# A change to a kernel

A Trainium2 kernel in Tile. Each change is traced through the code before it is run; then its result is given, and at the end why.

## The inputs

From the reference program:

~~~python
D_MODEL = 1024
BATCH = 1
SEQ = 1024
DEPTH = 1
N_META = 16
GRID_W = 64
HEAD_DIM = 128
N_Q_HEADS = 8
N_KV_HEADS = 2
Q_GROUP = N_Q_HEADS // N_KV_HEADS
Q_WIDTH = N_Q_HEADS * HEAD_DIM
KV_WIDTH = N_KV_HEADS * HEAD_DIM
RNN_WIDTH = D_MODEL
RNN_BLOCKS = 8
RNN_BLOCK = RNN_WIDTH // RNN_BLOCKS
CONV_W = 4
CONV_PAD_L = CONV_W // 2
CONV_PAD_R = CONV_W - 1 - CONV_PAD_L
RG_C = 8.0
ROPE_THETA = 10000.0
ROPE_AXIS_DIM = HEAD_DIM // 2
ROPE_PAIRS = ROPE_AXIS_DIM // 2
Q_BLOCK = 128
D_FF = ((8 * D_MODEL + 3 * 256 - 1) // (3 * 256)) * 256
IN_WIDTH = Q_WIDTH + 2 * KV_WIDTH + 2 * RNN_WIDTH + 2 * D_MODEL
EPS = 1e-6
kernel_name = 'hybrid_rglru_axial_gqa_encoder_block'
_drawn_inputs = setup_inputs
def setup_inputs(seed: int = 0) -> dict:
    key = jax.random.key(seed)
    ks = jax.random.split(key, 20)
    f32 = jnp.float32
    def nrm(k, shape, fan_in):
        return jax.random.normal(k, shape, f32) * (fan_in ** -0.5)
    x = jax.random.normal(ks[0], (BATCH, SEQ, D_MODEL), f32)
    meta_tokens = jax.random.normal(ks[1], (N_META, D_MODEL), f32)
    norm1_g = 1.0 + 0.05 * jax.random.normal(ks[2], (DEPTH, D_MODEL), f32)
    w_in = nrm(ks[3], (DEPTH, D_MODEL, IN_WIDTH), D_MODEL)
    conv_w = nrm(ks[4], (DEPTH, CONV_W, RNN_WIDTH), CONV_W)
    conv_b = 0.02 * jax.random.normal(ks[5], (DEPTH, RNN_WIDTH), f32)
    rg_wa = nrm(ks[6], (DEPTH, 2, RNN_BLOCKS, RNN_BLOCK, RNN_BLOCK), RNN_BLOCK)
    rg_ba = 0.02 * jax.random.normal(ks[7], (DEPTH, 2, RNN_WIDTH), f32)
    rg_wx = nrm(ks[8], (DEPTH, 2, RNN_BLOCKS, RNN_BLOCK, RNN_BLOCK), RNN_BLOCK)
    rg_bx = 0.02 * jax.random.normal(ks[9], (DEPTH, 2, RNN_WIDTH), f32)
    a_c = jax.random.uniform(ks[10], (DEPTH, 2, RNN_WIDTH), f32, 0.9, 0.999)
    s = a_c ** (1.0 / RG_C)
    rg_lambda = jnp.log(s) - jnp.log1p(-s)
    q_norm_g = 1.0 + 0.05 * jax.random.normal(ks[11], (DEPTH, HEAD_DIM), f32)
    k_norm_g = 1.0 + 0.05 * jax.random.normal(ks[12], (DEPTH, HEAD_DIM), f32)
    w_out = nrm(ks[13], (DEPTH, D_MODEL, D_MODEL), D_MODEL)
    norm2_g = 1.0 + 0.05 * jax.random.normal(ks[14], (DEPTH, D_MODEL), f32)
    w_ffn_in = nrm(ks[15], (DEPTH, D_MODEL, 2 * D_FF), D_MODEL)
    w_ffn_out = nrm(ks[16], (DEPTH, D_FF, D_MODEL), D_FF)
    return {'x': x, 'meta_tokens': meta_tokens, 'norm1_g': norm1_g, 'w_in': w_in,
            'conv_w': conv_w, 'conv_b': conv_b, 'rg_wa': rg_wa, 'rg_ba': rg_ba,
            'rg_wx': rg_wx, 'rg_bx': rg_bx, 'rg_lambda': rg_lambda,
            'q_norm_g': q_norm_g, 'k_norm_g': k_norm_g, 'w_out': w_out,
            'norm2_g': norm2_g, 'w_ffn_in': w_ffn_in, 'w_ffn_out': w_ffn_out}
def setup_inputs(seed=0):
    import zlib
    import numpy as np
    out = dict(_drawn_inputs(seed))
    spreads = {}
    factors = {'meta_tokens': 2.69, 'rg_ba': 41.979, 'rg_bx': 27.751, 'q_norm_g': 8.0, 'k_norm_g': 8.0}
    for name, (base, spread) in spreads.items():
        noise = np.random.default_rng([zlib.crc32(name.encode()), seed]).standard_normal(out[name].shape)
        drawn = base * np.exp(spread * noise) if base else spread * noise
        out[name] = __import__('jax').numpy.asarray(drawn.astype(out[name].dtype))
    for name, factor in factors.items():
        out[name] = (out[name] * factor).astype(out[name].dtype)
    return out
~~~

## The kernel

This version passes the check below.

~~~python
import math
from contextlib import ExitStack
import concourse.bass as bass
import concourse.tile as tile
from concourse import mybir
from concourse._compat import with_exitstack
F32 = mybir.dt.float32
F32R = mybir.dt.float32r
F16 = mybir.dt.float16
BF16 = mybir.dt.bfloat16
AF = mybir.ActivationFunctionType
ALU = mybir.AluOpType
AX = mybir.AxisListType
ENG = mybir.EngineType
PSUM = bass.MemoryType.PSUM
D = 1024
T = 1024
NM = 16
NK = T + NM
HD = 128
NH = 8
NKV = 2
NB = 8
DFF = 2816
NF = DFF // 128
EPS = 1e-6
C0 = NM + 512
PG = 4 * C0
KPAD = 1152
COL_Q, COL_K, COL_XR, COL_GR, COL_GA, COL_GM = 0, 1024, 1536, 2560, 3584, 4608
N_PAGES = 16
@with_exitstack
def tile_hybrid_encoder_block(
    ctx: ExitStack,
    tc: tile.TileContext,
    x: bass.AP,
    meta_tokens: bass.AP,
    norm1_g: bass.AP,
    w_in: bass.AP,
    conv_w: bass.AP,
    conv_b: bass.AP,
    rg_wa: bass.AP,
    rg_ba: bass.AP,
    rg_wx: bass.AP,
    rg_bx: bass.AP,
    rg_lambda: bass.AP,
    q_norm_g: bass.AP,
    k_norm_g: bass.AP,
    w_out: bass.AP,
    norm2_g: bass.AP,
    w_ffn_in: bass.AP,
    w_ffn_out: bass.AP,
    ident_in: bass.AP,
    cos_in: bass.AP,
    sin_in: bass.AP,
    out: bass.AP,
):
    nc = tc.nc
    V, S, G, PE, SP = nc.vector, nc.scalar, nc.gpsimd, nc.tensor, nc.sync
    x = x[0]
    out = out[0]
    w_in = w_in[0]
    w_out = w_out[0]
    w_ffn_in = w_ffn_in[0]
    w_ffn_out = w_ffn_out[0]
    dram = ctx.enter_context(tc.tile_pool(name="dram", bufs=1, space=bass.MemoryType.DRAM))
    const = ctx.enter_context(tc.tile_pool(name="const", bufs=1))
    pages = ctx.enter_context(tc.tile_pool(name="pages", bufs=N_PAGES))
    small = ctx.enter_context(tc.tile_pool(name="small", bufs=4))
    def page(shape, dtype, name):
        return pages.tile(shape, dtype, tag="pg", name=name)
    def f32(ap):
        return ap.bitcast(F32)
    def split(src, hi, lo):
        S.activation(out=hi, in_=src, func=AF.Copy)
        V.tensor_tensor(out=lo, in0=src, in1=f32(hi), op=ALU.subtract)
    def mm3(ps, terms):
        n = len(terms)
        for k, (lh, ll, rh, rl) in enumerate(terms):
            PE.matmul(out=ps, lhsT=lh, rhs=rh, start=(k == 0), stop=False)
            PE.matmul(out=ps, lhsT=lh, rhs=rl, start=False, stop=False)
            PE.matmul(out=ps, lhsT=ll, rhs=rh, start=False, stop=(k == n - 1))
    ident = const.tile([128, 128], F32, name="ident")
    SP.dma_start(out=ident, in_=ident_in)
    q_d = [dram.tile([2, HD, T], F32, name=f"q_d{h}") for h in range(NH)]
    rm_d = [dram.tile([128, T], F32, name=f"rm_d{b}") for b in range(NB)]
    mix_d = [dram.tile([128, T], F32, name=f"mix_d{h}") for h in range(NH - 1)]
    def rstd(sq_sum, n, count, scale=1.0):
        k = sq_sum.shape[1]
        v, sd, r, e = (small.tile([128, 4], F32, name=nm)[:n, :k] for nm in ("rv", "sd", "r", "re"))
        V.tensor_scalar(out=v, in0=sq_sum, scalar1=1.0 / count, scalar2=EPS, op0=ALU.mult, op1=ALU.add)
        S.activation(out=sd, in_=v, func=AF.Sqrt)
        V.reciprocal(out=r, in_=sd)
        V.tensor_tensor(out=e, in0=r, in1=r, op=ALU.mult)
        V.tensor_tensor(out=e, in0=e, in1=v, op=ALU.mult)
        V.tensor_scalar(out=e, in0=e, scalar1=-0.5 * scale, scalar2=1.5 * scale, op0=ALU.mult, op1=ALU.add)
        V.tensor_tensor(out=r, in0=r, in1=e, op=ALU.mult)
        return r
    def norm_rows(rows, n, gain, y):
        ss = small.tile([128, 1], F32, name="ss")
        S.activation(out=y, in_=rows, func=AF.Square, accum_out=ss[:n])
        r = rstd(ss[:n], n, D)
        V.scalar_tensor_tensor(out=y, in0=rows, scalar=r, in1=gain[:n], op0=ALU.mult, op1=ALU.mult)
    def real(c):
        return NM if c == 0 else 0
    kv_pool = tc.tile_pool(name="kv", bufs=1)
    kvp = kv_pool.__enter__()
    kT = kvp.tile([128, 2, NKV, NK], F32R, name="kT")
    vt = kvp.tile([128, 9, 2, NKV * HD], F16, name="vt")
    undo = kvp.tile([128, 1], F32, name="undo")
    X = [[[None, None], [None, None]], [[None, None], [None, None]]]
    for hl in range(2):
        for kh in range(2):
            X[hl][kh][0] = page([128, 4, C0], F32R, f"xn{hl}{kh}0")
            X[hl][kh][1] = page([128, 4, 512], F32R, f"xn{hl}{kh}1")
    def xs(hl, kk, c, a, b):
        return X[hl][kk // 4][c][:, kk % 4, a:b]
    psp = tc.tile_pool(name="ps1", bufs=1, space=PSUM)
    ps1 = psp.__enter__()
    def psA(name):
        return ps1.tile([128, 2, 512], F32, tag="A", bufs=3, name=name)
    def psB(name):
        return ps1.tile([128, 512], F32, tag="B", bufs=2, name=name)
    p1a_pool = tc.tile_pool(name="p1a", bufs=2)
    pa = p1a_pool.__enter__()
    g1b = pa.tile([128, D], F32, bufs=1, name="g1b")
    qgb = pa.tile([128, HD], F32, bufs=1, name="qgb")
    kgb = pa.tile([128, HD], F32, bufs=1, name="kgb")
    cosT = pa.tile([128, 8, HD], F32, bufs=1, name="cosT")
    sinT = pa.tile([128, 8, HD], F32, bufs=1, name="sinT")
    vm = pa.tile([128, NKV * HD], F32, bufs=1, name="vm")
    xt = {}
    def load_x(t):
        if t == "m":
            p = pa.tile([128, D], F32, bufs=1, name="xm")
            SP.dma_start(out=p[:NM], in_=meta_tokens)
            xt[t] = p[:NM]
        else:
            if t % 2 == 0:
                p = page([128, 2, D], F32, "xp")
                xt[t], xt[t + 1] = p[:, 0], p[:, 1]
            SP.dma_start(out=xt[t], in_=x[128 * t:128 * t + 128])
    def load_group(col):
        gp = []
        for j in range(2):
            raw = page([128, 4, 512], F32, "wraw")
            SP.dma_start(out=raw, in_=w_in[512 * j:512 * j + 512, col:col + 512].rearrange("(k p) c -> p k c", p=128))
            for i in range(2):
                w = page([128, 2, 2, 512], F32R, "wgrp")
                split(raw[:, 2 * i:2 * i + 2], w[:, :, 0], w[:, :, 1])
                gp.append(w)
        return gp
    def emit_norm(t):
        n, c, o = (NM, 0, 0) if t == "m" else (128, t // 4, real(t // 4) + 128 * (t % 4))
        rows = xt.pop(t)
        y = pa.tile([128, D], F32, name="y")
        norm_rows(rows, n, g1b, y[:n])
        ps = psA("xT")
        for kk in range(8):
            PE.transpose(out=ps[:, kk // 4, n * (kk % 4):n * (kk % 4) + n], in_=y[:n, 128 * kk:128 * kk + 128], identity=ident[:n, :n])
        for kh in range(2):
            src = ps[:, kh, 0:4 * n].rearrange("p (k t) -> p k t", k=4)
            split(src, X[0][kh][c][:, :, o:o + n], X[1][kh][c][:, :, o:o + n])
    def nat_project(ps, w, c, o):
        mm3(ps, [(xs(0, kk, c, o, o + 128), xs(1, kk, c, o, o + 128), w[kk // 2][:, kk % 2, 0], w[kk // 2][:, kk % 2, 1]) for kk in range(8)])
    def swap_terms(dst, src, sn, nh):
        s4 = src.rearrange("p h (a f i) -> p h a f i", a=2, f=2)
        d4 = dst.rearrange("p h (a f i) -> p h a f i", a=2, f=2)
        n4 = sn.rearrange("p (a f i) -> p a f i", a=2, f=2)
        for f in range(2):
            V.tensor_tensor(
                out=d4[:, :, :, f], in0=s4[:, :, :, 1 - f],
                in1=n4[:, :, f].unsqueeze(1).to_broadcast([128, nh, 2, 32]), op=ALU.mult,
            )
    def head_norm_rope(ps, n, nh, gain, t, scale):
        src = ps.rearrange("p (h d) -> p h d", h=nh)
        sq = pa.tile([128, 4, HD], F32, name="sq")
        S.activation(out=sq[:n, :nh], in_=src, func=AF.Square)
        ss = small.tile([128, 4], F32, name="hs")
        V.tensor_reduce(out=ss[:n, :nh], in_=sq[:n, :nh], axis=AX.X, op=ALU.add)
        r = rstd(ss[:n, :nh], n, HD, scale)
        qn = pa.tile([128, 4, HD], F32, name="qn")
        for h in range(nh):
            V.scalar_tensor_tensor(out=qn[:n, h], in0=src[:, h], scalar=r[:, h:h + 1], in1=gain[:n], op0=ALU.mult, op1=ALU.mult)
        if t == "m":
            return qn
        qs = pa.tile([128, 4, HD], F32, name="qs")
        swap_terms(qs[:, :nh], qn[:, :nh], sinT[:, t], nh)
        V.tensor_tensor(out=qn[:, :nh], in0=qn[:, :nh], in1=cosT[:, t].unsqueeze(1).to_broadcast([128, nh, HD]), op=ALU.mult)
        V.tensor_tensor(out=qn[:, :nh], in0=qn[:, :nh], in1=qs[:, :nh], op=ALU.add)
        return qn
    def emit_kv(t, w):
        c, o, n = (0, 0, NM) if t == "m" else (t // 4, real(t // 4) + 128 * (t % 4), 128)
        ps = psB("kvps")
        nat_project(ps, w, c, o)
        if t == "m":
            S.activation(out=vm[:NM], in_=ps[:NM, 256:512], func=AF.Copy)
        else:
            S.activation(out=vf[:, t], in_=ps[:, 256:512], func=AF.Copy)
        return head_norm_rope(ps[:n, 0:256], n, NKV, kgb, t, 1.0)
    def emit_kT(t, kn):
        n, o = (NM, T) if t == "m" else (128, 128 * t)
        ps = psA("kTps")
        for h in range(NKV):
            PE.transpose(out=ps[:, 0, n * h:n * h + n], in_=kn[:n, h], identity=ident[:n, :n])
        split(ps[:, 0, 0:NKV * n].rearrange("p (h t) -> p h t", h=NKV), kT[:, 0, :, o:o + n], kT[:, 1, :, o:o + n])
    def emit_q(t, w):
        ps = psB("qps")
        nat_project(ps, w, t // 4, real(t // 4) + 128 * (t % 4))
        return head_norm_rope(ps, 128, 4, qgb, t, HD ** -0.5)
    def emit_qT(t, g, qn):
        ps = psA("qTps")
        for h in range(4):
            PE.transpose(out=ps[:, 0, 128 * h:128 * h + 128], in_=qn[:, h], identity=ident)
        st = pa.tile([128, 2, 4, 128], F32R, name="qst")
        split(ps[:, 0].rearrange("p (h t) -> p h t", h=4), st[:, 0], st[:, 1])
        for h in range(4):
            SP.dma_start(out=q_d[4 * g + h][:, :, 128 * t:128 * t + 128].rearrange("l d t -> d l t"), in_=f32(st[:, :, h]))
    load_x(0)
    SP.dma_start(out=g1b, in_=norm1_g.to_broadcast([128, D]))
    wkv = load_group(COL_K)
    load_x("m")
    load_x(1)
    SP.dma_start(out=kgb, in_=k_norm_g.to_broadcast([128, HD]))
    SP.dma_start(out=cosT, in_=cos_in)
    SP.dma_start(out=sinT, in_=sin_in)
    SP.dma_start(out=qgb, in_=q_norm_g.to_broadcast([128, HD]))
    vf = page([128, 8, NKV * HD], F32, "vf")
    emit_norm(0)
    emit_norm("m")
    emit_norm(1)
    prev = None
    for t in range(8):
        if t + 2 < 8:
            load_x(t + 2)
            emit_norm(t + 2)
        cur = emit_kv(t, wkv)
        if prev is not None:
            emit_kT(*prev)
        prev = (t, cur)
    cur = emit_kv("m", wkv)
    emit_kT(*prev)
    prev = ("m", cur)
    rows = pa.tile([88, 128], F32, bufs=1, name="rows")
    SP.dma_start(out=rows[0:16], in_=rg_ba[0].rearrange("r (b c) -> (r b) c", c=128))
    SP.dma_start(out=rows[16:32], in_=rg_bx[0].rearrange("r (b c) -> (r b) c", c=128))
    SP.dma_start(out=rows[32:48], in_=rg_lambda[0].rearrange("r (b c) -> (r b) c", c=128))
    SP.dma_start(out=rows[48:80], in_=conv_w[0].rearrange("j (b c) -> (j b) c", c=128))
    SP.dma_start(out=rows[80:88], in_=conv_b.rearrange("o (b c) -> (o b) c", c=128))
    cst = const.tile([128, 88], F32, name="cst")
    cL = const.tile([128, 16], F32, name="cL")
    ncL = const.tile([128, 16], F32, name="ncL")
    def emit_consts():
        ps = psB("cps")
        PE.transpose(out=ps[:, 0:88], in_=rows, identity=ident[:88, :88])
        V.tensor_copy(out=cst, in_=ps[:, 0:88])
        lam = cst[:, 32:48]
        ng = const.tile([128, 16], F32, name="ng")
        z = const.tile([128, 16], F32, name="z")
        w = const.tile([128, 16], F32, name="lw")
        w2 = const.tile([128, 16], F32, name="lw2")
        acc = const.tile([128, 16], F32, name="lacc")
        V.tensor_scalar(out=ng, in0=lam, scalar1=-1.0, scalar2=None, op0=ALU.mult)
        V.tensor_tensor(out=z, in0=lam, in1=ng, op=ALU.min)
        S.activation(out=z, in_=z, func=AF.Exp)
        V.tensor_scalar(out=w, in0=z, scalar1=2.0, scalar2=None, op0=ALU.add)
        V.reciprocal(out=w, in_=w)
        V.tensor_tensor(out=w, in0=w, in1=z, op=ALU.mult)
        V.tensor_tensor(out=w2, in0=w, in1=w, op=ALU.mult)
        V.tensor_scalar(out=acc, in0=w2, scalar1=1.0 / 17, scalar2=1.0 / 15, op0=ALU.mult, op1=ALU.add)
        for k in (13, 11, 9, 7, 5, 3, 1):
            V.tensor_tensor(out=acc, in0=acc, in1=w2, op=ALU.mult)
            V.tensor_scalar(out=acc, in0=acc, scalar1=1.0 / k, scalar2=None, op0=ALU.add)
        V.tensor_tensor(out=acc, in0=acc, in1=w, op=ALU.mult)
        V.tensor_scalar(out=ng, in0=ng, scalar1=0.0, scalar2=None, op0=ALU.max)
        V.scalar_tensor_tensor(out=acc, in0=acc, scalar=2.0, in1=ng, op0=ALU.mult, op1=ALU.add)
        V.tensor_scalar(out=cL, in0=acc, scalar1=8.0, scalar2=None, op0=ALU.mult)
        V.tensor_scalar(out=ncL, in0=acc, scalar1=-8.0, scalar2=None, op0=ALU.mult)
    def emit_v():
        mx = small.tile([128, 2], F32, bufs=1, name="mx")
        V.memset(mx, 0.0)
        V.tensor_reduce(out=mx[:, 0:1], in_=vf, axis=AX.XY, op=ALU.max, apply_absolute_value=True)
        V.tensor_reduce(out=mx[:NM, 1:2], in_=vm[:NM], axis=AX.X, op=ALU.max, apply_absolute_value=True)
        m1 = small.tile([128, 1], F32, bufs=1, name="m1")
        V.tensor_tensor(out=m1, in0=mx[:, 0:1], in1=mx[:, 1:2], op=ALU.max)
        ma = small.tile([128, 1], F32, bufs=1, name="ma")
        G.partition_all_reduce(ma, m1, 128, bass.bass_isa.ReduceOp.absmax)
        V.tensor_scalar(out=ma, in0=ma, scalar1=1e-30, scalar2=None, op0=ALU.max)
        V.tensor_scalar(out=undo, in0=ma, scalar1=2.0 ** -28, scalar2=None, op0=ALU.mult)
        V.tensor_scalar(out=m1, in0=ma, scalar1=2.0 ** -14, scalar2=None, op0=ALU.mult)
        vsc = small.tile([128, 1], F32, bufs=1, name="vsc")
        V.reciprocal(out=vsc, in_=m1)
        V.memset(vt[:, 8], 0.0)
        for dst, src, n in ((vt[:, 0:8], vf, 128), (vt[:NM, 8:9], vm[:NM].unsqueeze(1), NM)):
            S.activation(out=dst[:, :, 0], in_=src, func=AF.Copy, scale=vsc[:n])
            V.scalar_tensor_tensor(out=dst[:, :, 1], in0=src, scalar=vsc[:n], in1=dst[:, :, 0], op0=ALU.mult, op1=ALU.subtract)
    for g in range(2):
        wq = load_group(COL_Q + 512 * g)
        for t in range(8):
            cur = emit_q(t, wq)
            if len(prev) == 2:
                emit_kT(*prev)
            else:
                emit_qT(*prev)
            prev = (t, g, cur)
        if g == 0:
            emit_v()
    emit_consts()
    emit_qT(*prev)
    p1a_pool.__exit__(None, None, None)
    p1b_pool = tc.tile_pool(name="p1b", bufs=1, reuse_waits="tile")
    pb = p1b_pool.__enter__()
    def load_block(col, pool, bufs):
        raw = pool.tile([128, 8, 128], F32, tag="raw", bufs=bufs, name="raw")
        SP.dma_start(out=raw, in_=w_in[:, col:col + 128].rearrange("(k p) c -> p k c", p=128))
        w = page([128, 2, 8, 128], F32R, "wblk")
        split(raw, w[:, 0], w[:, 1])
        return w
    def feat_project(ps, w, c, a, b):
        mm3(ps, [(w[:, 0, kk], w[:, 1, kk], xs(0, kk, c, a, b), xs(1, kk, c, a, b)) for kk in range(8)])
    def project_real(ps, w):
        feat_project(ps[:, 0], w, 0, NM, C0)
        feat_project(ps[:, 1], w, 1, 0, 512)
    H0 = C0 // 2
    def load_gates(b):
        raw = pb.tile([128, 2, 2, 128], F32, name="graw")
        SP.dma_start(out=raw[:, :, 0], in_=rg_wa[0][:, b].rearrange("r c d -> c r d"))
        SP.dma_start(out=raw[:, :, 1], in_=rg_wx[0][:, b].rearrange("r c d -> c r d"))
        w = pb.tile([128, 2, 2, 2, 128], F32R, name="gw")
        split(raw, w[:, 0], w[:, 1])
        return w
    def halves(ap):
        return ap[:, 0:C0].rearrange("p (j t) -> p j t", j=2)
    def xr_project(b, w):
        pA, pB = psA("xrA"), psB("xrB")
        feat_project(pA[:, 0, 0:H0], w, 0, 0, H0)
        feat_project(pA[:, 1, 0:H0], w, 0, H0, C0)
        feat_project(pB, w, 1, 0, 512)
        xp = pb.tile([128, NK + 3], F32, name="xrp")
        G.memset(xp[:, 0:2], 0.0)
        G.memset(xp[:, NK + 2:NK + 3], 0.0)
        S.activation(out=halves(xp[:, 2:]), in_=pA[:, :, 0:H0], func=AF.Copy)
        S.activation(out=xp[:, 2 + C0:2 + NK], in_=pB, func=AF.Copy)
        xc = pb.tile([128, NK], F32, bufs=2, name="xc")
        S.activation(out=xc, in_=xp[:, 0:NK], func=AF.Identity, scale=cst[:, 48 + b:49 + b], bias=cst[:, 80 + b:81 + b])
        for j in range(1, 4):
            V.scalar_tensor_tensor(
                out=xc, in0=xp[:, j:j + NK], scalar=cst[:, 48 + 8 * j + b:49 + 8 * j + b], in1=xc, op0=ALU.mult, op1=ALU.add,
            )
        xh = page([128, 2, NK], F32R, "xch")
        split(xc, xh[:, 0], xh[:, 1])
        return xc, xh
    def gm_project(b, w):
        pm = psA("gmA")
        project_real(pm, w)
        sg = pb.tile([128, T], F32, name="sg")
        S.activation(out=sg, in_=pm.rearrange("p j t -> p (j t)"), func=AF.Sigmoid)
        return sg
    def gr_project(b, w, sg):
        ps = psA("grA")
        project_real(ps, w)
        flat = ps.rearrange("p j t -> p (j t)")
        tg = pb.tile([128, T], F32, name="tg")
        S.activation(out=tg, in_=flat, func=AF.Square)
        V.tensor_scalar(out=tg, in0=tg, scalar1=0.044715, scalar2=1.0, op0=ALU.mult, op1=ALU.add)
        V.tensor_tensor(out=tg, in0=tg, in1=flat, op=ALU.mult)
        S.activation(out=tg, in_=tg, func=AF.Tanh, scale=math.sqrt(2.0 / math.pi))
        V.scalar_tensor_tensor(out=tg, in0=tg, scalar=1.0, in1=flat, op0=ALU.add, op1=ALU.mult)
        V.scalar_tensor_tensor(out=tg, in0=tg, scalar=0.5, in1=sg, op0=ALU.mult, op1=ALU.mult)
        return tg
    def gates(b, gw, xh):
        ri = []
        for r in range(2):
            p = page([128, 2, NK], F32, "ri")
            ri.append(p)
            for kind in range(2):
                wh, wl = gw[:, 0, r, kind], gw[:, 1, r, kind]
                bias = cst[:, 16 * kind + 8 * r + b:16 * kind + 8 * r + b + 1]
                def gate(ps, a, e):
                    mm3(ps, [(wh, wl, xh[:, 0, a:e], xh[:, 1, a:e])])
                pA = psA("gA")
                if r == 0:
                    pB = psB("gB")
                    gate(pA[:, 0, 0:H0], 0, H0)
                    gate(pA[:, 1, 0:H0], H0, C0)
                    gate(pB, C0, NK)
                    S.activation(out=halves(p[:, kind]), in_=pA[:, :, 0:H0], func=AF.Sigmoid, bias=bias)
                    S.activation(out=p[:, kind, C0:NK], in_=pB, func=AF.Sigmoid, bias=bias)
                else:
                    gate(pA[:, 0], NM, C0)
                    gate(pA[:, 1], C0, NK)
                    S.activation(out=p[:, kind, NM:NK], in_=pA.rearrange("p j t -> p (j t)"), func=AF.Sigmoid, bias=bias)
        return ri
    def decays(b, ri, xc):
        aa = []
        for r in range(2):
            p = ri[r]
            lo = 0 if r == 0 else NM
            q = page([128, 2, NK], F32, "aa")
            aa.append(q)
            rr, ii = p[:, 0, lo:NK], p[:, 1, lo:NK]
            a1, a2 = q[:, 0, lo:NK], q[:, 1, lo:NK]
            cc = slice(8 * r + b, 8 * r + b + 1)
            S.activation(out=a1, in_=rr, func=AF.Exp, scale=ncL[:, cc])
            S.activation(out=a2, in_=a1, func=AF.Square)
            S.activation(out=rr, in_=rr, func=AF.Tanh, scale=cL[:, cc])
            V.scalar_tensor_tensor(out=rr, in0=a2, scalar=1.0, in1=rr, op0=ALU.add, op1=ALU.mult)
            V.tensor_tensor(out=ii, in0=ii, in1=xc[:, lo:NK], op=ALU.mult)
        return aa
    def scans(b, ri, aa, tg):
        for r in range(2):
            rr = ri[r][:, 0, (0 if r == 0 else NM):NK]
            S.activation(out=rr, in_=rr, func=AF.Sqrt)
        for r in range(2):
            p, q = ri[r], aa[r]
            lo = 0 if r == 0 else NM
            rr, ii, a1 = p[:, 0, lo:NK], p[:, 1, lo:NK], q[:, 0, lo:NK]
            V.tensor_tensor(out=ii, in0=ii, in1=rr, op=ALU.mult)
            if r:
                rr, ii, a1 = rr[:, ::-1], ii[:, ::-1], a1[:, ::-1]
            V.tensor_tensor_scan(out=rr, data0=a1, data1=ii, initial=0.0, op0=ALU.mult, op1=ALU.add)
        hf, hb = ri[0][:, 0, NM:NK], ri[1][:, 0, NM:NK]
        V.tensor_tensor(out=hf, in0=hf, in1=hb, op=ALU.add)
        V.tensor_tensor(out=hf, in0=hf, in1=tg, op=ALU.mult)
        SP.dma_start(out=rm_d[b], in_=hf)
    w_xr = load_block(COL_XR, pb, 3)
    w_gm = load_block(COL_GM, pb, 3)
    gw = load_gates(0)
    conv = xr_project(0, w_xr)
    for b in range(NB):
        w_gr = load_block(COL_GR + 128 * b, pb, 3)
        sg = gm_project(b, w_gm)
        ri = gates(b, gw, conv[1])
        if b + 1 < NB:
            w_xr = load_block(COL_XR + 128 * (b + 1), pb, 3)
            gw = load_gates(b + 1)
        tg = gr_project(b, w_gr, sg)
        aa = decays(b, ri, conv[0])
        if b + 1 < NB:
            w_gm = load_block(COL_GM + 128 * (b + 1), pb, 3)
            conv = xr_project(b + 1, w_xr)
        else:
            wga = load_block(COL_GA, pb, 3)
        scans(b, ri, aa, tg)
    def load_head(h):
        q = page([128, 2, T], F32R, "qh")
        G.dma_start(out=q, in_=q_d[h].rearrange("l d t -> d l t"))
        return q
    ga0 = page([128, 2, T], F32, "gar")
    ps = psA("ga0")
    project_real(ps, wga)
    S.activation(out=ga0[:, 0], in_=ps.rearrange("p j t -> p (j t)"), func=AF.Copy)
    SP.dma_start(out=ga0[:, 1], in_=rm_d[0])
    p1b_pool.__exit__(None, None, None)
    psp.__exit__(None, None, None)
    p2_pool = tc.tile_pool(name="p2", bufs=2, reuse_waits="tile")
    p2 = p2_pool.__enter__()
    psp = tc.tile_pool(name="ps2", bufs=1, space=PSUM, reuse_waits="tile")
    ps2 = psp.__enter__()
    SB = [ps2.tile([128, 3, 512], F32, name=f"S{i}") for i in range(2)]
    KC = 348
    for s in SB:
        V.memset(s[:, 2, NK - 2 * KC:KC], -1e30)
    PP = [p2.tile([128, 2, KPAD], F16, bufs=1, name=f"PP{i}") for i in range(3)]
    for p in PP:
        G.memset(p[:, :, NK:KPAD], 0.0)
    n_tile = [0]
    PT = {}
    def emit_scores(h, i, q):
        kv = h // 4
        n = n_tile[0]
        n_tile[0] += 1
        s = SB[n % 2]
        pair = PP[n % 3]
        for j in range(3):
            a, e = KC * j, min(KC * j + KC, NK)
            qs = slice(128 * i, 128 * i + 128)
            mm3(s[:, j, 0:e - a], [(q[:, 0, qs], q[:, 1, qs], kT[:, 0, kv, a:e], kT[:, 1, kv, a:e])])
        nm = small.tile([128, 1], F32, name="nm")
        V.tensor_reduce(out=nm, in_=s[:, :, 0:KC], axis=AX.XY, op=ALU.max, negate=True)
        p = p2.tile([128, 3, KC], F32, name="p")
        den = small.tile([128, 1], F32, name="den")
        S.activation(out=p, in_=s[:, :, 0:KC], func=AF.Exp, bias=nm, accum_out=den)
        r = small.tile([128, 1], F32, name="pr")
        V.tensor_scalar(out=den, in0=den, scalar1=2.0 ** -14, scalar2=None, op0=ALU.mult)
        V.reciprocal(out=r, in_=den)
        pf = p.rearrange("p j k -> p (j k)")[:, 0:NK]
        S.activation(out=pair[:, 0, 0:NK], in_=pf, func=AF.Copy, scale=r)
        V.scalar_tensor_tensor(out=pair[:, 1, 0:NK], in0=pf, scalar=r, in1=pair[:, 0, 0:NK], op0=ALU.mult, op1=ALU.subtract)
        if i % 2 == 0:
            PT[h, i // 2] = p2.tile([128, 18, 256], F16, name="PT")
        SP.dma_start_transpose(
            out=PT[h, i // 2][:, :, 128 * (i % 2):128 * (i % 2) + 128], in_=pair.rearrange("p l k -> p (l k)"),
        )
    def emit_pv(h, u, gar):
        kv = h // 4
        pt = PT.pop((h, u))
        ps = ps2.tile([128, 256], F32, name="pv")
        vs = slice(HD * kv, HD * kv + HD)
        terms = [(j, 0, j) for j in range(9)] + [(j, 0, 9 + j) for j in range(9)] + [(j, 1, j) for j in range(9)]
        for n, (j, hl, m) in enumerate(terms):
            PE.matmul(out=ps, lhsT=vt[:, j, hl, vs], rhs=pt[:, m], start=(n == 0), stop=(n == len(terms) - 1))
        c = slice(256 * u, 256 * u + 256)
        V.scalar_tensor_tensor(out=gar[:, 0, c], in0=ps, scalar=undo, in1=gar[:, 0, c], op0=ALU.mult, op1=ALU.mult)
        V.tensor_tensor(out=gar[:, 1, c], in0=gar[:, 1, c], in1=gar[:, 0, c], op=ALU.add)
        if h < NH - 1:
            SP.dma_start(out=mix_d[h][:, c], in_=gar[:, 1, c])
    def ga_steps(h):
        raw = page([128, 8, 128], F32, "raw")
        SP.dma_start(out=raw, in_=w_in[:, COL_GA + 128 * h:COL_GA + 128 * h + 128].rearrange("(k p) c -> p k c", p=128))
        w = page([128, 2, 8, 128], F32R, "wblk")
        split(raw, w[:, 0], w[:, 1])
        gar = page([128, 2, T], F32, "gar")
        SP.dma_start(out=gar[:, 1], in_=rm_d[h])
        def steps():
            for c in range(2):
                ps = ps2.tile([128, 512], F32, name="gap")
                a = real(c)
                for k4 in range(4):
                    for kk in (2 * k4, 2 * k4 + 1):
                        lh, ll, rh, rl = w[:, 0, kk], w[:, 1, kk], xs(0, kk, c, a, a + 512), xs(1, kk, c, a, a + 512)
                        PE.matmul(out=ps, lhsT=lh, rhs=rh, start=(kk == 0), stop=False)
                        PE.matmul(out=ps, lhsT=lh, rhs=rl, start=False, stop=False)
                        PE.matmul(out=ps, lhsT=ll, rhs=rh, start=False, stop=(kk == 7))
                    if k4 == 3:
                        V.tensor_copy(out=gar[:, 0, 512 * c:512 * c + 512], in_=ps)
                    yield
        return gar, steps()
    M = [[[None, None], [None, None]], [[None, None], [None, None]]]
    def load_mix(kh, c):
        hs = [h for h in range(4 * kh, 4 * kh + 4) if h < NH - 1]
        raw = page([128, 4, 512], F32, "mraw")
        for j, h in enumerate(hs):
            SP.dma_start(out=raw[:, j], in_=mix_d[h][:, 512 * c:512 * c + 512])
        for hl in range(2):
            M[hl][kh][c] = page([128, 4, 512], F32R, f"M{hl}{kh}{c}")
        k = len(hs)
        split(raw[:, 0:k], M[0][kh][c][:, 0:k], M[1][kh][c][:, 0:k])
    def load_wout(n, pool):
        ws = []
        for j in range(4):
            raw = pool(j)
            SP.dma_start(out=raw, in_=w_out[256 * j:256 * j + 256, 512 * n:512 * n + 512].rearrange("(k p) c -> p k c", p=128))
            w = page([128, 2, 2, 512], F32R, "wo")
            split(raw, w[:, :, 0], w[:, :, 1])
            ws.append(w)
        return ws
    pend = []
    gar = ga0
    q = load_head(0)
    for h in range(NH):
        S.activation(out=gar[:, 0], in_=gar[:, 0], func=AF.Sigmoid)
        if h + 1 < NH:
            gar_n, steps = ga_steps(h + 1)
        else:
            gar_n, steps = None, iter(())
        for i in range(8):
            emit_scores(h, i, q)
            if i == 1 and h + 1 < NH:
                q_n = load_head(h + 1)
            next(steps, None)
            if i % 2 == 1:
                pend.append((h, i // 2, gar))
            if i % 2 == 0 and len(pend) > 1 or i % 2 == 1 and len(pend) > 2:
                emit_pv(*pend.pop(0))
            if h == NH - 1 and 3 <= i < 7:
                load_mix((i - 3) % 2, (i - 3) // 2)
        last = gar
        gar, q = gar_n, q_n
    for c in range(2):
        while pend and pend[0][1] // 2 == c:
            emit_pv(*pend.pop(0))
        cs = slice(512 * c, 512 * c + 512)
        split(last[:, 1, cs], M[0][1][c][:, 3], M[1][1][c][:, 3])
    p2_pool.__exit__(None, None, None)
    psp.__exit__(None, None, None)
    kv_pool.__exit__(None, None, None)
    p3_pool = tc.tile_pool(name="p3", bufs=1, reuse_waits="tile")
    p3 = p3_pool.__enter__()
    psp = tc.tile_pool(name="ps3", bufs=1, space=PSUM, reuse_waits="tile")
    ps3 = psp.__enter__()
    def bank(name):
        return ps3.tile([128, 512], F32, tag="bk", bufs=8, name=name)
    def raw3(shape):
        return p3.tile(shape, F32, tag="raw", bufs=4, name="raw3")
    g2b = p3.tile([128, D], F32, name="g2b")
    SP.dma_start(out=g2b, in_=norm2_g.to_broadcast([128, D]))
    hres = []
    for t in range(8):
        ht = p3.tile([128, D], F32, name=f"h{t}")
        hres.append(ht)
    HN = [[[None, None], [None, None]], [[None, None], [None, None]]]
    def out_tile(t, n, wo):
        c, o = t // 4, 128 * (t % 4)
        ps = bank("ops")
        mm3(ps, [
            (M[0][kk // 4][c][:, kk % 4, o:o + 128], M[1][kk // 4][c][:, kk % 4, o:o + 128], wo[kk // 2][:, kk % 2, 0], wo[kk // 2][:, kk % 2, 1])
            for kk in range(8)
        ])
        hs = hres[t][:, 512 * n:512 * n + 512]
        V.tensor_tensor(out=hs, in0=hs, in1=ps, op=ALU.add)
    def norm2_rows(t):
        y = p3.tile([128, D], F32, tag="y", bufs=2, name="y2")
        norm_rows(hres[t], 128, g2b, y)
        return y
    def norm2_T(t, y):
        c, o = t // 4, 128 * (t % 4)
        for kh in range(2):
            ps = bank("hT")
            for k in range(4):
                kk = 4 * kh + k
                PE.transpose(out=ps[:, 128 * k:128 * k + 128], in_=y[:, 128 * kk:128 * kk + 128], identity=ident)
            if HN[0][kh][c] is None:
                for hl in range(2):
                    HN[hl][kh][c] = page([128, 4, 512], F32R, f"hn{hl}{kh}{c}")
            split(ps.rearrange("p (k t) -> p k t", k=4), HN[0][kh][c][:, :, o:o + 128], HN[1][kh][c][:, :, o:o + 128])
    ys = []
    for c in range(2):
        for n in range(2):
            wo = load_wout(n, lambda j: raw3([128, 2, 512]))
            for t in range(4 * c, 4 * c + 4):
                if n == 0:
                    SP.dma_start(out=hres[t], in_=x[128 * t:128 * t + 128])
                out_tile(t, n, wo)
                if ys:
                    norm2_T(*ys.pop(0))
                if n == 1:
                    ys.append((t, norm2_rows(t)))
    def load_ffn(f):
        ws = []
        for col in (128 * f, DFF + 128 * f):
            raw = raw3([128, 8, 128])
            SP.dma_start(out=raw, in_=w_ffn_in[:, col:col + 128].rearrange("(k p) c -> p k c", p=128))
            w = page([128, 2, 8, 128], F32R, "wi")
            split(raw, w[:, 0], w[:, 1])
            ws.append(w)
        raw = raw3([128, D])
        SP.dma_start(out=raw, in_=w_ffn_out[128 * f:128 * f + 128])
        w = page([128, 2, D], F32R, "wfo")
        split(raw, w[:, 0], w[:, 1])
        return ws[0], ws[1], w
    def ffn_in(f, wg, wu, c):
        pg, pu = bank("pg"), bank("pu")
        for ps, w in ((pg, wg), (pu, wu)):
            mm3(ps, [(w[:, 0, kk], w[:, 1, kk], HN[0][kk // 4][c][:, kk % 4], HN[1][kk // 4][c][:, kk % 4]) for kk in range(8)])
        sg = p3.tile([128, 512], F32, tag="sg", bufs=2, name="sg3")
        S.activation(out=sg, in_=pg, func=AF.Silu)
        V.tensor_tensor(out=sg, in0=sg, in1=pu, op=ALU.mult)
        cs = slice(512 * c, 512 * c + 512)
        split(sg, act[f][:, 0, cs], act[f][:, 1, cs])
    def ffn_out(f, w):
        for t in range(8):
            for n in range(2):
                ts, ns = slice(128 * t, 128 * t + 128), slice(512 * n, 512 * n + 512)
                ps = bank("po")
                mm3(ps, [(act[f][:, 0, ts], act[f][:, 1, ts], w[:, 0, ns], w[:, 1, ns])])
                V.tensor_tensor(out=hres[t][:, ns], in0=hres[t][:, ns], in1=ps, op=ALU.add)
            if f == NF - 1:
                SP.dma_start(out=out[128 * t:128 * t + 128], in_=hres[t])
        act.pop(f)
    act = {}
    wo_prev = None
    for f in range(NF):
        wg, wu, wo = load_ffn(f)
        act[f] = page([128, 2, T], F32R, "act")
        ffn_in(f, wg, wu, 0)
        while ys:
            norm2_T(*ys.pop(0))
        ffn_in(f, wg, wu, 1)
        if wo_prev is not None:
            ffn_out(f - 1, wo_prev)
        wo_prev = wo
    ffn_out(NF - 1, wo_prev)
    p3_pool.__exit__(None, None, None)
    psp.__exit__(None, None, None)
_INS = [
    "x", "meta_tokens", "norm1_g", "w_in", "conv_w", "conv_b", "rg_wa", "rg_ba", "rg_wx", "rg_bx", "rg_lambda",
    "q_norm_g", "k_norm_g", "w_out", "norm2_g", "w_ffn_in", "w_ffn_out",
]
_OUTS = [((1, 1024, 1024), "float32")]
def _constants():
    import numpy as np
    grid_w, pairs = 64, 32
    inv = np.exp(-np.log(np.float32(10000.0)) * np.arange(pairs, dtype=np.float32) / np.float32(pairs)).astype(np.float32)
    tok = np.arange(T)
    ang = np.stack([(tok // grid_w).astype(np.float32)[:, None] * inv, (tok % grid_w).astype(np.float32)[:, None] * inv], 1)
    cos, sin = np.cos(ang).astype(np.float32), np.sin(ang).astype(np.float32)
    cos = np.stack([cos, cos], 2).reshape(8, 128, HD).transpose(1, 0, 2)
    sin = np.stack([-sin, sin], 2).reshape(8, 128, HD).transpose(1, 0, 2)
    return {
        "ident": np.eye(128, dtype=np.float32),
        "cos": np.ascontiguousarray(cos),
        "sin": np.ascontiguousarray(sin),
    }
def kernel(**inputs):
    import numpy as _np
    import concourse.bacc as _bacc
    import concourse.tile as _tile
    from concourse import mybir as _mybir
    from concourse.bass_utils import run_bass_kernel_spmd as _run
    nc = _bacc.Bacc("TRN2", target_bir_lowering=False, num_devices=1)
    arrays, args = {}, []
    for name, a in [(n, inputs[n]) for n in _INS] + list(_constants().items()):
        a = _np.ascontiguousarray(a)
        arrays[f"in_{name}_dram"] = a
        args.append(nc.dram_tensor(f"in_{name}_dram", a.shape, _mybir.dt.from_np(a.dtype), kind="ExternalInput").ap())
    for i, (shape, dtype) in enumerate(_OUTS):
        dt = _mybir.dt.from_np(_np.dtype(dtype))
        args.append(nc.dram_tensor(f"out_{i}_dram", shape, dt, kind="ExternalOutput").ap())
    with _tile.TileContext(nc) as tc:
        tile_hybrid_encoder_block(tc, *args)
    r = _run(nc, [arrays], core_ids=[0])
    got = tuple(r.results[0][f"out_{i}_dram"] for i in range(len(_OUTS)))
    return got[0]
~~~

## The check

Each version is built for the chip and then run in the instruction-level simulator with its race detector on. The run must end, and the outputs must be finite and agree with the reference within bounds. A version can fail by a data race, a semaphore race, a deadlock, NaN or inf, wrong values, a read of memory that it has not written, or a refusal by the build. The simulator fills memory that was never written with NaN and refuses most reads of bytes that still belong to an earlier tile. Tile gives a tile its slot at its first write; tiles of one tag take their slots in the order in which the code first writes them, while other ready work may be reordered; a deadlock over slots is found when the kernel is built. The race detector takes semaphore waits and drains, with what follows from them, as order. Queue order serves between TensorE's matmuls and transposes, except in the row-tile case below; on another engine it does not order a compute instruction's write after an earlier compute instruction's read, whatever the distance. It also counts as data races, when nothing orders them, two engines on one PSUM bank and 32-partition quadrant, reads included; two matmuls from different row tiles of one tiling mode into one bank and quadrant; and two Pool instructions in which different Q7 cores both read or both write the same 16 partitions, the cores being counted from each operand's start partition. A wait on an engine's compute instruction covers its earlier compute instructions. Most reads of SBUF or PSUM bytes last written under another tensor's name are refused, padding included.

## Change 1, to the kernel above

~~~diff
--- before.py
+++ after.py
@@ -28,7 +28,7 @@
 PG = 4 * C0
 KPAD = 1152
 COL_Q, COL_K, COL_XR, COL_GR, COL_GA, COL_GM = 0, 1024, 1536, 2560, 3584, 4608
-N_PAGES = 16
+N_PAGES = 15
 @with_exitstack
 def tile_hybrid_encoder_block(
     ctx: ExitStack,
@@ -67,8 +67,11 @@
     const = ctx.enter_context(tc.tile_pool(name="const", bufs=1))
     pages = ctx.enter_context(tc.tile_pool(name="pages", bufs=N_PAGES))
     small = ctx.enter_context(tc.tile_pool(name="small", bufs=4))
+    rawp = ctx.enter_context(tc.tile_pool(name="rawp", bufs=3))
     def page(shape, dtype, name):
         return pages.tile(shape, dtype, tag="pg", name=name)
+    def raw_tile(shape):
+        return rawp.tile(shape, F32, tag="raw", name="raw")
     def f32(ap):
         return ap.bitcast(F32)
     def split(src, hi, lo):
@@ -123,32 +126,33 @@
         return ps1.tile([128, 512], F32, tag="B", bufs=2, name=name)
     p1a_pool = tc.tile_pool(name="p1a", bufs=2)
     pa = p1a_pool.__enter__()
-    g1b = pa.tile([128, D], F32, bufs=1, name="g1b")
+    g1b = page([128, D], F32, "g1b")
     qgb = pa.tile([128, HD], F32, bufs=1, name="qgb")
     kgb = pa.tile([128, HD], F32, bufs=1, name="kgb")
-    cosT = pa.tile([128, 8, HD], F32, bufs=1, name="cosT")
-    sinT = pa.tile([128, 8, HD], F32, bufs=1, name="sinT")
+    rope = page([128, 2, 8, HD], F32, "rope")
+    cosT, sinT = rope[:, 0], rope[:, 1]
     vm = pa.tile([128, NKV * HD], F32, bufs=1, name="vm")
     xt = {}
+    slots = []
     def load_x(t):
+        if not slots:
+            p = page([128, 2, D], F32, "xp")
+            slots.extend([p[:, 0], p[:, 1]])
+        d = slots.pop(0)
         if t == "m":
-            p = pa.tile([128, D], F32, bufs=1, name="xm")
-            SP.dma_start(out=p[:NM], in_=meta_tokens)
-            xt[t] = p[:NM]
+            xt[t] = d[:NM]
+            SP.dma_start(out=xt[t], in_=meta_tokens)
         else:
-            if t % 2 == 0:
-                p = page([128, 2, D], F32, "xp")
-                xt[t], xt[t + 1] = p[:, 0], p[:, 1]
-            SP.dma_start(out=xt[t], in_=x[128 * t:128 * t + 128])
+            xt[t] = d
+            SP.dma_start(out=d, in_=x[128 * t:128 * t + 128])
     def load_group(col):
         gp = []
-        for j in range(2):
-            raw = page([128, 4, 512], F32, "wraw")
-            SP.dma_start(out=raw, in_=w_in[512 * j:512 * j + 512, col:col + 512].rearrange("(k p) c -> p k c", p=128))
-            for i in range(2):
-                w = page([128, 2, 2, 512], F32R, "wgrp")
-                split(raw[:, 2 * i:2 * i + 2], w[:, :, 0], w[:, :, 1])
-                gp.append(w)
+        for j in range(4):
+            raw = raw_tile([128, 2, 512])
+            SP.dma_start(out=raw, in_=w_in[256 * j:256 * j + 256, col:col + 512].rearrange("(k p) c -> p k c", p=128))
+            w = page([128, 2, 2, 512], F32R, "wgrp")
+            split(raw, w[:, :, 0], w[:, :, 1])
+            gp.append(w)
         return gp
     def emit_norm(t):
         n, c, o = (NM, 0, 0) if t == "m" else (128, t // 4, real(t // 4) + 128 * (t % 4))
@@ -174,7 +178,7 @@
             )
     def head_norm_rope(ps, n, nh, gain, t, scale):
         src = ps.rearrange("p (h d) -> p h d", h=nh)
-        sq = pa.tile([128, 4, HD], F32, name="sq")
+        sq = pa.tile([128, 4, HD], F32, bufs=1, name="sq")
         S.activation(out=sq[:n, :nh], in_=src, func=AF.Square)
         ss = small.tile([128, 4], F32, name="hs")
         V.tensor_reduce(out=ss[:n, :nh], in_=sq[:n, :nh], axis=AX.X, op=ALU.add)
@@ -310,8 +314,8 @@
     p1a_pool.__exit__(None, None, None)
     p1b_pool = tc.tile_pool(name="p1b", bufs=1, reuse_waits="tile")
     pb = p1b_pool.__enter__()
-    def load_block(col, pool, bufs):
-        raw = pool.tile([128, 8, 128], F32, tag="raw", bufs=bufs, name="raw")
+    def load_block(col):
+        raw = raw_tile([128, 8, 128])
         SP.dma_start(out=raw, in_=w_in[:, col:col + 128].rearrange("(k p) c -> p k c", p=128))
         w = page([128, 2, 8, 128], F32R, "wblk")
         split(raw, w[:, 0], w[:, 1])
@@ -347,7 +351,7 @@
             V.scalar_tensor_tensor(
                 out=xc, in0=xp[:, j:j + NK], scalar=cst[:, 48 + 8 * j + b:49 + 8 * j + b], in1=xc, op0=ALU.mult, op1=ALU.add,
             )
-        xh = page([128, 2, NK], F32R, "xch")
+        xh = pb.tile([128, 2, NK], F32R, name="xch")
         split(xc, xh[:, 0], xh[:, 1])
         return xc, xh
     def gm_project(b, w):
@@ -423,24 +427,24 @@
         V.tensor_tensor(out=hf, in0=hf, in1=hb, op=ALU.add)
         V.tensor_tensor(out=hf, in0=hf, in1=tg, op=ALU.mult)
         SP.dma_start(out=rm_d[b], in_=hf)
-    w_xr = load_block(COL_XR, pb, 3)
-    w_gm = load_block(COL_GM, pb, 3)
+    w_xr = load_block(COL_XR)
+    w_gm = load_block(COL_GM)
     gw = load_gates(0)
     conv = xr_project(0, w_xr)
     for b in range(NB):
-        w_gr = load_block(COL_GR + 128 * b, pb, 3)
+        w_gr = load_block(COL_GR + 128 * b)
         sg = gm_project(b, w_gm)
         ri = gates(b, gw, conv[1])
         if b + 1 < NB:
-            w_xr = load_block(COL_XR + 128 * (b + 1), pb, 3)
+            w_xr = load_block(COL_XR + 128 * (b + 1))
             gw = load_gates(b + 1)
         tg = gr_project(b, w_gr, sg)
         aa = decays(b, ri, conv[0])
         if b + 1 < NB:
-            w_gm = load_block(COL_GM + 128 * (b + 1), pb, 3)
+            w_gm = load_block(COL_GM + 128 * (b + 1))
             conv = xr_project(b + 1, w_xr)
         else:
-            wga = load_block(COL_GA, pb, 3)
+            wga = load_block(COL_GA)
         scans(b, ri, aa, tg)
     def load_head(h):
         q = page([128, 2, T], F32R, "qh")
@@ -506,10 +510,7 @@
         if h < NH - 1:
             SP.dma_start(out=mix_d[h][:, c], in_=gar[:, 1, c])
     def ga_steps(h):
-        raw = page([128, 8, 128], F32, "raw")
-        SP.dma_start(out=raw, in_=w_in[:, COL_GA + 128 * h:COL_GA + 128 * h + 128].rearrange("(k p) c -> p k c", p=128))
-        w = page([128, 2, 8, 128], F32R, "wblk")
-        split(raw, w[:, 0], w[:, 1])
+        w = load_block(COL_GA + 128 * h)
         gar = page([128, 2, T], F32, "gar")
         SP.dma_start(out=gar[:, 1], in_=rm_d[h])
         def steps():
@@ -536,12 +537,12 @@
             M[hl][kh][c] = page([128, 4, 512], F32R, f"M{hl}{kh}{c}")
         k = len(hs)
         split(raw[:, 0:k], M[0][kh][c][:, 0:k], M[1][kh][c][:, 0:k])
-    def load_wout(n, pool):
+    def load_wout(n):
         ws = []
         for j in range(4):
-            raw = pool(j)
+            raw = raw_tile([128, 2, 512])
             SP.dma_start(out=raw, in_=w_out[256 * j:256 * j + 256, 512 * n:512 * n + 512].rearrange("(k p) c -> p k c", p=128))
-            w = page([128, 2, 2, 512], F32R, "wo")
+            w = page([128, 2, 2, 512], F32R, "wo") if j < 2 else page3([128, 2, 2, 512], F32R, "wo3")
             split(raw, w[:, :, 0], w[:, :, 1])
             ws.append(w)
         return ws
@@ -581,8 +582,8 @@
     ps3 = psp.__enter__()
     def bank(name):
         return ps3.tile([128, 512], F32, tag="bk", bufs=8, name=name)
-    def raw3(shape):
-        return p3.tile(shape, F32, tag="raw", bufs=4, name="raw3")
+    def page3(shape, dtype, name):
+        return p3.tile(shape, dtype, tag="pg3", bufs=2, name=name)
     g2b = p3.tile([128, D], F32, name="g2b")
     SP.dma_start(out=g2b, in_=norm2_g.to_broadcast([128, D]))
     hres = []
@@ -617,7 +618,7 @@
     ys = []
     for c in range(2):
         for n in range(2):
-            wo = load_wout(n, lambda j: raw3([128, 2, 512]))
+            wo = load_wout(n)
             for t in range(4 * c, 4 * c + 4):
                 if n == 0:
                     SP.dma_start(out=hres[t], in_=x[128 * t:128 * t + 128])
@@ -629,12 +630,12 @@
     def load_ffn(f):
         ws = []
         for col in (128 * f, DFF + 128 * f):
-            raw = raw3([128, 8, 128])
+            raw = raw_tile([128, 8, 128])
             SP.dma_start(out=raw, in_=w_ffn_in[:, col:col + 128].rearrange("(k p) c -> p k c", p=128))
             w = page([128, 2, 8, 128], F32R, "wi")
             split(raw, w[:, 0], w[:, 1])
             ws.append(w)
-        raw = raw3([128, D])
+        raw = raw_tile([128, D])
         SP.dma_start(out=raw, in_=w_ffn_out[128 * f:128 * f + 128])
         w = page([128, 2, D], F32R, "wfo")
         split(raw, w[:, 0], w[:, 1])
@@ -662,7 +663,7 @@
     wo_prev = None
     for f in range(NF):
         wg, wu, wo = load_ffn(f)
-        act[f] = page([128, 2, T], F32R, "act")
+        act[f] = page3([128, 2, T], F32R, "act")
         ffn_in(f, wg, wu, 0)
         while ys:
             norm2_T(*ys.pop(0))
~~~

### Trace

**1. Diff, in order.**
- `N_PAGES` goes from 16 to 15. This is the slot count of tag `pg`.
- A new pool `rawp` has tag `raw`, 3 buffers.
- `g1b` moves from `pa` to a `pg` page. `cosT`/`sinT` become halves of one `pg` page, `rope`.
- `load_x` hands out halves of `xp` pages through `slots`. The meta rows take a half too.
- `load_group` stages through `raw_tile` in four pieces of 256 rows.
- `sq` drops to one buffer.
- `load_block` loses its pool arguments and stages in `rawp`.
- `xch` moves from a page to `pb`, one buffer.
- `ga_steps` calls `load_block`.
- `load_wout` stages in `rawp`, with pieces 2 and 3 in `page3`.
- `raw3` gives way to `page3` (tag `pg3`, 2 buffers). `load_ffn` uses `rawp`, and `act` uses `page3`.

**2. Space.** The largest page is `[128, 4, C0]` F32R: 4 × 528 × 4 = 8448 bytes. Fifteen take 126720. `rawp` takes 3 × 4096 = 12288. `const` is 512 + 352 + 7 × 64 = 1312. `small`, padded to 32 bytes, is 9 tags × 4 × 32 + 4 × 32 = 1280. `kv` is 16640 + 9216 + 32 = 25888. The subtotal is 167488.
- p1a: 512 + 512 + 1024 + 8192 (`y`) + 2048 (`sq`) + 4096 (`qn`) + 4096 (`qs`) + 8192 (`qst`) + 512 (`rows`) = 29184.
- p1b: 2048 + 4096 + 4192 + 8320 + 4096 + 4096 + 8320 = 35168.
- p2: 13824 (`PP`) + 8384 (`p`) + 18432 (`PT`) = 40640, for a total of 208128.
- p3, with `kv` gone: 141600 + 4096 + 32768 + 8192 + 4096 + 16384 = 207136.

The Trainium skill's SBUF page gives about 208 KiB usable on trn2. The largest sum, 208128, leaves about 4700 bytes, so space does not refuse the build.

**3. `load_x` halves.** By hand: `load_x(0)` makes xp0 and takes half 0. `load_x("m")` takes xp0 half 1, and `load_x(1)` makes xp1 and takes half 0. `load_x(2)` takes xp1 half 1. Tokens 3 and 4 take xp2, 5 and 6 take xp3, and 7 takes xp4 half 0. For "m", `d[:NM]` is written by the DMA, and `norm_rows` reads exactly those 16 rows. No read is unwritten.

**4. `load_group` indices.** Piece `j` covers rows 256j to 256j+255 as `(k p)` with k = 2. `nat_project` reads `w[kk // 2][:, kk % 2, ...]`, which is row block kk. That agrees. Each `raw` tile is freed by its own `split`, so three buffers rotate.

**5. Does tag `pg` have enough slots in the key/value loop?** First writes in code order:
- `load_x(0)`: xp0, 1 live.
- `g1b`: 2 live.
- `load_group(COL_K)`: four `wgrp`, 6 live.
- `load_x(1)`: xp1, 7 live.
- `rope`, through the DMA into `cosT`: 8 live.
- `emit_norm(0)`: four X pages with c = 0, 12 live.

`emit_norm("m")` ends the reads of xp0. `emit_norm(1)` adds nothing.

Loop t = 0: `load_x(2)` uses xp1. `emit_kv(0)` first writes `vf`. With xp0 released, 12 are live: `g1b`, 4 `wgrp`, xp1, `rope`, 4 X, `vf`.

Loop t = 1: `load_x(3)` takes xp2. xp1 is releasable after `norm_rows(2)`. The live pages are `g1b`, 4 `wgrp`, `rope`, 4 X, `vf` and xp2, which makes 12.

Loop t = 2: `load_x(4)` takes xp2 half 1. `emit_norm(4)` has c = 4 // 4 = 1, so its splits first-write the other four X pages. Those would make 16 with xp2 held. Is this already the block? `norm_rows` copies the normalised rows into `y`, which lives in `pa`, and the transposes read `y`. The last read of xp2 is therefore the `V.scalar_tensor_tensor` before the splits. xp2 can be released, and the fourth X page can have its slot. The count stands at 15: 1 `g1b` + 4 `wgrp` + 1 `rope` + 8 X + 1 `vf`.

**6. Loop t = 3.** `load_x(5)` finds `slots` empty and writes a new page, xp3. All 15 slots are held. Which of them can come free without xp3?
- `g1b` is read by `norm_rows(rows, n, g1b, y[:n])` for tokens 5, 6 and 7. Token 5 sits in xp3.
- The four `wgrp` pages are read by `emit_kv` up to t = 7 and "m". `emit_kv(5)` needs X columns that only `emit_norm(5)` writes.
- `rope` is read in `head_norm_rope` for every t in the key loop and again for both query groups.
- `vf` is written by `emit_kv` up to t = 7 and read in `emit_v`, after query group 0.
- The X pages serve every projection up to the gate steps of head 7.

Every holder waits for work that needs xp3, and xp3 waits for a holder.

**7. Could reordering escape it?** First writes within a tag follow code order. `vf` is first written in `emit_kv(0)`, and the c = 1 X pages in `emit_norm(4)`, both before xp3. Tokens 5 to 7 have no other storage. Running `emit_kv(3)` or `emit_kv(4)` early frees no page. No schedule supplies a sixteenth slot.

In the old code `g1b`, `cosT` and `sinT` lay in `pa`. The same point held 4 + 8 + 1 = 13 pages plus `xp`, out of 16.

**8. Remaining places.**
- `xch` with one buffer: `gates(b)` is its last reader and comes before `xr_project(b + 1)`, so the buffer turns over.
- `sq` with one buffer: the reduce of one tile precedes the next `Square`, and Tile supplies the wait.
- `pg3`: `act[f]` needs `act[f - 2]` finished. `ffn_out(f - 2)` is issued in trip f − 1, before it. The `wo3` pairs are released after each group of four `out_tile` calls.
- `page3` is defined before the first call of `load_wout`.
- The rewritten `ga_steps` reads the same columns as before. No new operand touches PSUM.

None of these adds a fault.

**9. Weighing.** The two pages added to the tag and the slot removed from it leave xp3 without a slot on every schedule. Tile detects a deadlock over slots while building, before any value is computed. Nothing else found comes earlier. The forecast is a deadlock at the first write of the `xp` page for token 5.

Verdict before the run: it deadlocks (chance of passing: 3 in 100).

### Result

The version deadlocked.

~~~text
DeadlockException: Deadlock detected!
Tile raw_911 (needed by I-912, InstDMACopy from kernel.py::152) is waiting for a slot of tag 'raw' (without tag= or offset=, a tile's tag is its name) of pool 'rawp' (bufs=3); all of that tag's slots are held by raw_896, raw_901, raw_906.
Tile xp_479 (needed by I-480, InstDMACopy from kernel.py::147) is waiting for a slot of tag 'pg' of pool 'pages' (bufs=15); all of that tag's slots are held by g1b_114, rope_117, vf_149, wgrp_124, wgrp_129, wgrp_134, wgrp_139, xn000_100, xn001_101, xn010_102, xn011_103, xn100_104, xn101_105, xn110_106, xn111_107.
If the tiles on a line above must be live at the same time, raise bufs= for their tag or give some of them another tag.
  line 711, in kernel: with _tile.TileContext(nc) as tc:
~~~

## Trying a fix

Step 6 found this fault: xp_479, the page for token 5, waits while all 15 slots of `pg` are held, g1b_114 among them. The raw_911 line likely follows from it. A repair must supply one slot; g1b needs only 4096 bytes and fits in `pa`.

~~~diff
--- before.py
+++ after.py
@@ -127,5 +127,5 @@
     p1a_pool = tc.tile_pool(name="p1a", bufs=2)
     pa = p1a_pool.__enter__()
-    g1b = page([128, D], F32, "g1b")
+    g1b = pa.tile([128, D], F32, bufs=1, name="g1b")
     qgb = pa.tile([128, HD], F32, bufs=1, name="qgb")
     kgb = pa.tile([128, HD], F32, bufs=1, name="kgb")
~~~

Without g1b the holders are 4 `wgrp`, `rope`, 8 X pages and `vf`, which is 14, so xp3 takes the fifteenth slot and xp4 follows it. Phase 1a grows to 33280 bytes, 200768 in total, below the phase 2 sum. Later peaks recount to 15 in the block loop and 14 in attention. The risk is a fault that the deadlock hid; code order shows none. Chance of passing: 90 in 100.

The patched version passed the check.

The patched version passes, though not run on a chip. The run confirms that 15 slots suffice once `g1b` lies in `pa`. It does not test the counts in the forecast: "15 in the block loop" should be 14, since `gr_project` has released `w_gr` before the next `w_gm`. The patch cures the fault and gives up the move of `g1b` to a page. One slot serves xp3, then xp4. Moving `vf` instead would also fit.

## Why change 1 failed

The rule is that a slot is given at first write and tiles of one tag are first written in code order, so a transient tile needs a slot that is not held for readers that depend on it. It comes from the stated check, and the message confirms it here. Before the change, 16 slots for 13 long-lived pages left three for the transient ones.

On a chip. The build stops while the instructions are being ordered, so no program exists and nothing reaches a chip.

The trace in hindsight. Step 6 decided it, with the 15 holders counted in step 5. The space sums of step 2 recount to 208128 and 207136 bytes. Step 6 left unmentioned that staging tiles of tag `raw` would block too; they are likely those of query group 0, whose `wgrp` pages queue behind `xp`. The closings in step 8 on `xch`, `sq` and `pg3` are not tested by the failing run, but the patched version keeps all three unchanged and passes. The trace named no second fault, and none showed.

To carry over. When a change moves long-lived tiles into a shared tag or lowers its `bufs`, count the tiles that stay live at every later first write of that tag, in code order, and check that one slot remains for the transient tile on which their last readers depend.
